# A change to a kernel

A Trainium2 kernel in raw Bass. Each change is traced through the code before it is run; then its result is given, and at the end why.

## The inputs

From the reference program:

~~~python
D_MODEL = 1024
BATCH = 1
SEQ = 512
DEPTH = 2
CHUNK = 64
Q_BLOCK = 128
N_A_LAYERS = DEPTH // 2
N_B_LAYERS = DEPTH - N_A_LAYERS
RWKV_HEAD = 64
RWKV_HEADS = D_MODEL // RWKV_HEAD
DECAY_LORA = 64
ICLR_LORA = 64
GATE_LORA = 160
LNX_EPS = 64e-5
MLA_HEADS = 16
QK_NOPE = 64
QK_ROPE = 32
V_HEAD = 64
Q_LORA = 384
KV_LORA = 256
ROPE_THETA = 10000.0
NEG_INF = -1e30
D_FF = 2816
CONV_W = 3
NORM_EPS = 1e-6
DEPTH_2 = 1
POOL_WIDTH = 512
POOL_WINDOWS = (2, 4, 8, 16)
N_POOL_GROUPS = len(POOL_WINDOWS)
POOL_GROUP = POOL_WIDTH // N_POOL_GROUPS
N_Q_HEADS = 8
N_KV_HEADS = 2
HEAD_DIM = 64
Q_GROUP = N_Q_HEADS // N_KV_HEADS
Q_WIDTH = N_Q_HEADS * HEAD_DIM
KV_WIDTH = N_KV_HEADS * HEAD_DIM
WINDOW = 128
BLOCK = 128
N_BRANCHES = 2
IN_WIDTH = POOL_WIDTH + Q_WIDTH + 2 * KV_WIDTH + N_BRANCHES * D_MODEL
D_FF_2 = ((8 * D_MODEL + 3 * 256 - 1) // (3 * 256)) * 256
EPS = 1e-6
_drawn_inputs = setup_inputs
def setup_inputs(seed=0):
    out = dict(first_inputs(seed))
    for name, value in second_inputs(seed + 1).items():
        if name != "x":
            out[name + "_2"] = value
    return out
def setup_inputs(seed=0):
    import zlib
    import numpy as np
    out = dict(_drawn_inputs(seed))
    spreads = {}
    factors = {'ffn_conv_b': 6.281,
     'a_w1': 8.0,
     'a_w2': 8.0,
     'norm_mix_2': 4.552,
     'pool_scale_2': 5.578,
     'sink_2': 64.0,
     'norm_ffn_2': 2.993}
    for name, (base, spread) in spreads.items():
        noise = np.random.default_rng([zlib.crc32(name.encode()), seed]).standard_normal(out[name].shape)
        drawn = base * np.exp(spread * noise) if base else spread * noise
        out[name] = __import__('jax').numpy.asarray(drawn.astype(out[name].dtype))
    for name, factor in factors.items():
        out[name] = (out[name] * factor).astype(out[name].dtype)
    return out
~~~

## The kernel

This version passes the check below. Parts that the changes do not touch are left out, as marked.

~~~python
from contextlib import ExitStack
import numpy as np
import concourse.bass as bass
from concourse import mybir
F32 = mybir.dt.float32
F32R = mybir.dt.float32r
ALU = mybir.AluOpType
ACT = mybir.ActivationFunctionType
AX = mybir.AxisListType
P = 128
T = 512
D = 1024
DT = D // P
TT = T // P
HEAD = 64
CHUNK = 64
NCH = T // CHUNK
# ... lines 18 to 20 left out
SLOTS = 4
# ... lines 22 to 41 left out
VEC, NVEC = columns([("norm_g", 64), ("mu", 48), ("kv_norm", 8), ("kv_a_norm", 2), ("q_norm", 3), ("norm_mix", 8),
# ... lines 43 to 75 left out
PHASES = phase_list()
ORDER = [p[0] for p in PHASES]
UNITS = {p[0]: p[1] for p in PHASES}
KS = {p[0]: p[2] for p in PHASES}
BY_SLOT = ("mix",)
# ... lines 81 to 91 left out
START = starts()
FOLLOWS = dict(zip(ORDER, ORDER[1:] + ["end"]))
NORM_AT = {}
_first = 0
for _i, (_name, _n) in enumerate([("n_mix", 8), ("n_wo", 8), ("n_f0", 8), ("n_f0out", 8), ("n_mla", 8), ("n_ckv", 2),
                                  ("n_cq", 3), ("n_ow", 8), ("n_f1", 8), ("n_f1out", 8), ("n_in", 8), ("n_f2", 8),
                                  ("n_final", 8)]):
    NORM_AT[_name] = (_i, _first, _n)
    _first += _n
NORMED_AT, _first = {}, 0
for _name, _n in (("f0", 8), ("kv", 8), ("q", 8), ("ckv", 2), ("cq", 3), ("f1", 8), ("in", 8), ("f2", 8)):
    NORMED_AT[_name] = (_first, _n)
    _first += _n
LATE_NORM = {"f0": ("norm_g", 16), "f1": ("norm_g", 48), "f2": ("norm_ffn", 0)}
SCALED_AT, _first = {}, 0
# ... lines 107 to 112 stand in the diff
V_MIX = 2
def tiles_of(name, i, r):
    return HEAD_TILES[(SLOTS * i + r) % 3] if name == "heads" else KS[name][r]
def head_unit(u):
    return u % SLOTS, START["heads"][u % SLOTS] + u // SLOTS
def over_units(eng, name, body, ahead=None, peel=0):
    n, first = UNITS[name], START[name]
    def one(i, r):
        if ahead is not None:
            v = r + LEAD
            ahead(name, i + v // SLOTS, v % SLOTS, first[v % SLOTS] + i + v // SLOTS)
        body(i, r, first[r] + i)
    main = 0 if name in STRAIGHT else max(n - (LEAD if ahead is not None else 0), 0) // SLOTS
    for i in range(peel):
        for r in range(SLOTS):
            one(i, r)
    if main > 1:
        with eng.Fori(peel, main) as i:
            for r in range(SLOTS):
                one(i, r)
    elif main == 1:
        for r in range(SLOTS):
            one(0, r)
    for u in range(SLOTS * main, n):
        if ahead is not None:
            g = FLAT.index((name, u)) + LEAD
            if g < len(FLAT) and (FLAT[g][0] == name or name not in FENCES):
                ahead_of(ahead, g)
        body(u // SLOTS, u % SLOTS, first[u % SLOTS] + u // SLOTS)
# ... lines 142 to 147 left out
def build(nc, dram, out_d):
    with ExitStack() as ctx:
# ... lines 150 to 156 left out
        ROW = T * 4
# ... lines 158 to 160 left out
        opnd = {n: (at(f"{n}_hi", [P, DT, T], o, F32R), at(f"{n}_lo", [P, DT, T], o + 8 * ROW, F32R))
# ... lines 162 to 168 left out
        vecs = at("vecs", [P, NVEC], place(NVEC * 4))
        omu = at("one_minus_mu", [P, 48], place(192))
        tmp = [at(f"tmp{i}", [P, T], place(ROW)) for i in range(2)]
        sq = [at(f"sq{i}", [P, T], place(ROW)) for i in range(2)]
        STD0 = place(ROW)
        std = at("std", [P, T], STD0)
        rstd = at("rstd", [P, T], place(ROW))
        G0 = place(ROW + 32)
        G1 = place(ROW)
        gpad, gconv = at("gpad", [P, T + 2], G0), at("gconv", [P, T], G1)
        gact = sq
        def const(name, rows=slice(0, P), lo=0, hi=None):
            a, n = CONST[name] if name in CONST else LATE[name]
            return (consts if name in CONST else late)[rows, a + lo:a + (n if hi is None else hi)]
        def column(buf, a, j, rows=slice(0, P)):
            return buf[rows, a + j:a + j + 1] if isinstance(j, int) else buf[rows, bass.ds(j + a, 1)]
        def vec(name, j, rows=slice(0, P)):
            return column(vecs, VEC[name][0], j, rows)
# ... lines 187 to 190 left out
        hp = at("hp", [P, DT, T + 1], M0)
# ... lines 192 to 215 left out
        gain = scratch("gain", (P, NCH, HEAD))
# ... lines 217 to 246 left out
        bank = [ctx.enter_context(nc.psum_tensor(f"bank{b}", [P, T], F32)) for b in range(8)]
        def signals(text):
            return [ctx.enter_context(nc.semaphore(n)) for n in text.split()]
# ... lines 250 to 257 stand in the diff
            "mix_base mix_tmp mix_high mix_low zeroed")
        (gate_padded, conv0, conv_done, gate_act, act_scaled, hid_tmp, hid_high) = signals(
            "gate_padded conv0 conv_done gate_act act_scaled hid_tmp hid_high")
        v_loaded = [ctx.enter_context(nc.semaphore(f"v_loaded{i}")) for i in range(2)]
        (lora_loaded, lora_done, prep_step, near_ready, norm_step, ends_copied, sigw_ready, agate_ready, ggate_ready, ksq_ready, vs_ready,
         cum_ready, ksum_ready, knorm_ready, decay_ready, invdec_ready, adec_ready, bdec_ready,
         kdec_ready, rdec_ready, rkr_ready, rkrsum_ready, bonus_ready) = signals(
# ... lines 265 to 279 left out
        (pool_loaded, pool_win, pool_dev, pool_done, pool_tmp, pool_high, pool_low, v2_done, v2_ready,
         q2_copied, s2_done, s2_biased, max2, bias2_ready, sink2_done, den2, inv2, p2_ready, p2t_done,
         p2t_ready, o2_done, ya_high, ya_low, mix_b, merged_tmp, merged_high) = signals(
            "pool_loaded pool_win pool_dev pool_done pool_tmp pool_high pool_low v2_done v2_ready q2_copied "
            "s2_done s2_biased max2 bias2_ready sink2_done den2 inv2 p2_ready p2t_done p2t_ready o2_done "
            "ya_high ya_low mix_b merged_tmp merged_high")
        def score_bank(p, n):
            return 6 if (p, n) == (0, 1) else 4 - 4 * p + n
# ... lines 288 to 293 stand in the diff
            for s in range(SLOTS):
                eng.wait_ge(bank_free[s], START[FOLLOWS[name]][s])
        def read_down(act, name, dst, r):
# ... lines 297 to 308 left out
        def _(sp):
            for j in range(DT):
                sp.dma_start(x[:, j, :], dram["x"][:, j, :]).then_inc(x_loaded, 16)
                if j == 1:
                    sp.dma_start(consts[:, :], dram["consts"]).then_inc(const_loaded, 16)
                    sp.dma_start(vecs[:, :], dram["vecs"]).then_inc(const_loaded, 16)
            def load(name):
                def body(i, r, c):
                    n = tiles_of(name, i, r)
                    src = dram[f"{name}{r}"][bass.ds(i, 1)] if name in BY_SLOT else dram[name][bass.ds(SLOTS * i + r, 1)]
# ... lines 319 to 350 left out
            sp.dma_start(x[:, :, :], dram["x"]).then_inc(x_back, 16)
            sp.dma_start(late[:, :], dram["late"]).then_inc(const_loaded, 16)
            for p in range(2):
                for e in range(2):
                    sp.dma_start(kf[e][p][QK:QK + TT, :], dram["mask_k"]).then_inc(const_loaded, 16)
                sp.dma_start(qf[0][p][QK:QK + TT, :], dram["mask_q"]).then_inc(const_loaded, 16)
# ... lines 357 to 382 left out
        def _(act):
# ... lines 384 to 388 left out
            def square(name, source, j):
                i, first, n = NORM_AT[name]
                if j >= 2:
                    act.wait_ge(sq_used, first - i + j - 1)
                act.activation(sq[(first + j) % 2][:, :], source(j), ACT.Square).then_inc(sq_ready, 1)
            def root_mean(name):
                i, first, n = NORM_AT[name]
# ... lines 396 to 402 stand in the diff
                    ready(j)
                    square(name, source, j)
                root_mean(name)
            def gained(name, j):
                vecs_at, first = LATE_NORM[name]
                act.activation(opnd["a"][0][:, j, :], x[:, j, :], ACT.Copy, scale=vec(vecs_at, first + j))\
# ... lines 409 to 415 left out
            def square_units(phase, name, source, read=None, tag=None):
                def body(i, r, c):
# ... lines 418 to 426 left out
            def normed(name, dst):
                first, n = NORMED_AT[name]
                for j in range(n):
                    act.wait_ge(normed_tmp, SCALED_AT[name] + j + 1)
                    act.activation(dst[0][:, j, :], tmp[j % 2][:, :], ACT.Copy).then_inc(normed_high, 1)
            def x_updated(name):
                return lambda j: act.wait_ge(x_ready, RESID_AT[name] + j + 1)
            def mix_base_of(phase, j, par):
                act.activation(sq[par][:, :], tile(hp, j, 1, T + 1), ACT.Copy,
                               scale=column(omu, MIXES[phase][1] * DT, j)).then_inc(mix_base, 1)
            def mix_high_of(phase, j, par):
                q, _, dst = MIXES[phase]
                act.wait_ge(mix_tmp, j + (q * DT + 1))
                act.activation(tile(opnd[dst][0], j), tmp[par][:, :], ACT.Copy).then_inc(mix_high, 1)
# ... lines 441 to 452 left out
            def read_out(name, write, mix=None):
                def body(i, r, c):
                    act.wait_ge(unit_done[r], c + 1)
                    write(i, r).then_inc(bank_free[r], 1)
                    if mix is not None:
                        mix_tile(mix, SLOTS * i + r, r % 2)
                    if name == "r":
                        v_base_of(SLOTS * i + r)
                over_units(act, name, body, high)
            act.wait_ge(const_loaded, 32)
# ... lines 463 to 469 stand in the diff
            mix_tiles("a1")
            def read_lora(i, r, c):
# ... lines 472 to 482 left out
            def prep_inputs(q):
                act.wait_ge(lora_loaded, q * 32 + 32)
                act.activation(k_sq[:, :], tile(k_t, q), ACT.Square, scale=tv("k_k")).then_inc(ksq_ready, 1)
# ... lines 486 to 488 left out
            def prep_norm(q):
                act.wait_ge(ksum_ready, q + 1)
                act.activation(k_norm[:, :], bank[7][:, :], ACT.Sqrt).then_inc(knorm_ready, 1)
# ... lines 492 to 496 left out
            def prep_decay(q, first=False):
# ... lines 498 to 501 left out
                act.activation(decay[:, :, 1:CHUNK + 1], c3, ACT.Exp, scale=-DECAY_C).then_inc(decay_ready, 1)
                act.activation(inv_decay[:, :], cum[:, :], ACT.Exp, scale=DECAY_C).then_inc(invdec_ready, 1)
# ... lines 504 to 519 left out
            def deviation_root(j):
# ... lines 521 to 523 left out
                act.activation(y_std[:, :], bank[7][:, :], ACT.Sqrt, bias=const("lnx_eps")).then_inc(ystd_ready, 1)
# ... lines 525 to 568 left out
            for j in range(DT):
                act.activation(opnd["a"][0][:, j, :], z_t[:, j, :], ACT.Copy).then_inc(z_high, 1)
# ... lines 571 to 574 left out
            def ffn(tag):
                for p, kt in enumerate(PARTS):
                    hidden = HIDDEN_AT[tag] + sum(PARTS[:p])
                    def gate_up(i, r, c):
                        h = 2 * i + (hidden + r // 2)
                        if r % 2 == 0:
                            act.wait_ge(bank_free[r], c + 1)
                            if tag == "f2":
                                act.wait_ge(hid_tmp, h)
                                act.activation(gact[0][:, :], gconv[:, :], ACT.Silu).then_inc(gate_act, 1)
                            else:
# ... lines 586 to 588 left out
                                act.activation(gconv[:, :], gpad[:, 2:T + 2], ACT.Identity,
                                               scale=column(vecs, base + 2, 4 * ft), bias=column(vecs, base + 3, 4 * ft))\
                                    .then_inc(gate_padded, 1)
                        else:
                            if tag != "f2":
                                act.wait_ge(conv_done, h + 1)
                                act.wait_ge(hid_tmp, h)
                                act.activation(gact[0][:, :], gconv[:, :], ACT.Gelu_apprx_tanh).then_inc(gate_act, 1)
# ... lines 597 to 611 left out
            norm("n_ckv", lambda j: down_kv[:, j, :], lambda j: act.wait_ge(bank_free[j], START["kvd"][j] + 1))
            normed("ckv", ckv)
            over_units(act, "qd", lambda i, r, c: read_down(act, "qd", down_q, r), high)
            norm("n_cq", lambda j: down_q[:, j, :], lambda j: act.wait_ge(bank_free[j], START["qd"][j] + 1))
# ... lines 616 to 652 left out
            def output_high(i):
                act.wait_ge(ot_done, i + 1)
                act.activation(opnd["a"][0][:, i, :], bank[3][:, :], ACT.Copy).then_inc(o_high, 1)
# ... lines 656 to 687 left out
            def read_in(i, r, c):
# ... lines 689 to 692 left out
                elif u < 8:
                    act.activation(q2[:, u - 4, :], bank[r][:, :], ACT.Copy, scale=HEAD ** -0.5).then_inc(bank_free[r], 1)
# ... lines 695 to 697 left out
            for g in range(4):
                act.wait_ge(pool_done, g + 1)
                act.wait_ge(pool_low, g)
                act.activation(tmp[0][:, :], bank[4][:, :], ACT.Copy, scale=vec("pool_scale", g)).then_inc(pool_tmp, 1)
                act.wait_ge(pool_tmp, g + 1)
                act.activation(yp[0][:, g, :], tmp[0][:, :], ACT.Copy).then_inc(pool_high, 1)
# ... lines 704 to 730 left out
            def mix(i, r, c):
# ... lines 732 to 735 left out
                if r == SLOTS - 1:
                    act.wait_ge(merged_tmp, i + 1)
                    act.activation(tile(opnd["c"][0], i), tmp[0][:, :], ACT.Copy).then_inc(merged_high, 1)
# ... lines 739 to 743 left out
        def _(dve):
            def low(name, i, r, c):
                n = tiles_of(name, i, r)
                dve.wait_ge(w_high[r], c + 1)
# ... lines 748 to 758 stand in the diff
                dve.scalar_tensor_tensor(opnd["a"][1][:, j, :], x[:, j, :], vec(vecs_at, first + j),
                                         opnd["a"][0][:, j, :].bitcast(F32), ALU.mult, ALU.subtract)\
                    .then_inc(normed_low, 1)
# ... lines 762 to 768 stand in the diff
                    if tag and j:
                        gained_low(tag, j - 1)
                if tag:
                    gained_low(tag, DT - 1)
# ... lines 773 to 779 stand in the diff
                scale(0)
                for j in range(n):
                    if j + 1 < n:
                        if j >= 1:
                            dve.wait_ge(normed_low, first + j)
                        scale(j + 1)
                    dve.wait_ge(normed_high, first + j + 1)
                    dve.tensor_tensor(dst[1][:, j, :], tmp[j % 2][:, :], dst[0][:, j, :].bitcast(F32),
                                      ALU.subtract).then_inc(normed_low, 1)
            def mix_tmp_of(phase, j, par):
                q, which, _ = MIXES[phase]
                dve.wait_ge(mix_base, j + (q * DT + 1))
                dve.scalar_tensor_tensor(tmp[par][:, :], tile(hp, j, 0, T), column(vecs, VEC["mu"][0] + which * DT, j),
                                         sq[par][:, :], ALU.mult, ALU.add).then_inc(mix_tmp, 1)
# ... lines 794 to 801 left out
            def mix_tiles(phase):
                first = MIXES[phase][0] * DT
                if first:
                    dve.wait_ge(mix_low, first)
                mix_tmp_of(phase, 0, 0)
                for j in range(DT):
                    if j + 1 < DT:
                        if j:
                            dve.wait_ge(mix_low, first + j)
                        mix_tmp_of(phase, j + 1, (j + 1) % 2)
                    mix_low_of(phase, j, j % 2)
            def v_mix_of(j):
                dve.wait_ge(v_based, j + 1)
                dve.scalar_tensor_tensor(tile(v_mix, j), tile(hp, j, 0, T), column(vecs, VEC["mu"][0] + V_MIX * DT, j),
                                         tile(v_mix, j), ALU.mult, ALU.add).then_inc(v_mixed, 1)
            def mixing(name, mix):
                def body(i, r, c):
                    mix_tile(mix, SLOTS * i + r, r % 2)
                    if name == "r":
                        v_mix_of(SLOTS * i + r)
                over_units(dve, name, body, low)
            dve.memset(hp[:, :, 0:1], 0.0).then_inc(h_ready, 1)
# ... lines 824 to 833 stand in the diff
            mix_tiles("r")
            mixing("r", "k")
            mixing("k", "w1")
# ... lines 837 to 859 left out
            def prep_mix(q):
                dve.wait_ge(lora_loaded, q * 32 + 32)
                dve.tensor_scalar(omka, tv("k_a"), -1.0, 1.0, ALU.mult, ALU.add).then_inc(prep_step, 1)
# ... lines 863 to 865 left out
            def prep_inverse(q, n):
                dve.wait_ge(prep_step, step(q, "kclamp"))
                dve.reciprocal(quarter(k_inv, n), quarter(k_clamp, n)).then_inc(prep_step, 1)
# ... lines 869 to 872 left out
            def prep_factor(q):
                dve.wait_ge(agate_ready, q + 1)
                dve.wait_ge(prep_step, step(q, "omka"))
                dve.tensor_scalar(k_fac[:, :], a_gate[:, :], tv("k_a"), omka, ALU.mult, ALU.add).then_inc(prep_step, 1)
# ... lines 877 to 931 left out
            def output_root(j, n):
                dve.wait_ge(ystd_ready, j + 1)
                dve.reciprocal(quarter(y_rstd, n), quarter(y_std, n)).then_inc(norm_step, 1)
# ... lines 935 to 941 left out
            def output_bonus(j):
                dve.wait_ge(norm_step, j * 7 + 6)
                dve.wait_ge(bonus_ready, j + 1)
                dve.tensor_tensor(y_n[:, :], y_dev[:, :], tile(k_t, j), ALU.add).then_inc(norm_step, 1)
# ... lines 946 to 949 left out
            def core(j, ahead=True):
# ... lines 951 to 1000 left out
                for h in range(2):
                    dve.tensor_tensor(halves(chunks(trans), h), halves_of(1 - h), half, ALU.add).then_inc(tr_ready, 1)
# ... lines 1003 to 1018 left out
                for ch in range(1, NCH - 1):
                    dve.wait_ge(carried, j * (NCH - 2) + ch)
                    dve.scalar_tensor_tensor(states[:, ch + 1, :], bank[ch % 2][:, 0:HEAD], ends[:, ch, 0:1],
                                             gain[:, ch, :], ALU.mult, ALU.add).then_inc(state_ready, 1)
# ... lines 1023 to 1056 left out
            dve.wait_ge(x_back, 16)
            residual("w_o", ("norm_g", 8), "f0")
            root("n_f0")
            def ffn(tag):
                for p, kt in enumerate(PARTS):
                    hidden = HIDDEN_AT[tag] + sum(PARTS[:p])
                    def gate_up(i, r, c):
                        h = 2 * i + (hidden + r // 2)
                        if r % 2 == 0:
# ... lines 1066 to 1078 stand in the diff
                            dve.scalar_tensor_tensor(gconv[:, :], gpad[:, 1:T + 1], column(vecs, base + 1, 4 * ft),
                                                     gconv[:, :], ALU.mult, ALU.add).then_inc(conv0, 1)
                            dve.wait_ge(conv0, h + 1)
                            dve.scalar_tensor_tensor(gconv[:, :], gpad[:, 0:T], column(vecs, base, 4 * ft),
# ... lines 1083 to 1089 stand in the diff
                            dve.tensor_tensor(tmp[par][:, :], gact[0][:, :], bank[r][:, :], ALU.mult)\
                                .then_inc(hid_tmp, 1)
                            dve.wait_ge(hid_high, h + 1)
                            t = 2 * i + r // 2
                            dve.tensor_tensor(tile(opnd["b"][1], t), tmp[par][:, :], tile(opnd["b"][0], t).bitcast(F32),
                                              ALU.subtract).then_inc(bank_free[r], 1)
                    def read_down_proj(i, r, c):
# ... lines 1097 to 1101 left out
                        else:
                            ins = dve.tensor_tensor(dst, dst, bank[r][:, :], ALU.add)
                            ins.then_inc(bank_free[r], 1)
                    over_units(dve, f"{tag}gu{p}", gate_up, low)
                    if p:
                        wait_evacuated(dve, f"{tag}dn{p - 1}")
                    over_units(dve, f"{tag}dn{p}", read_down_proj, low)
                wait_evacuated(dve, f"{tag}dn{len(PARTS) - 1}")
# ... lines 1110 to 1116 stand in the diff
            root("n_mla")
            dve.wait_ge(const_loaded, 16 * LOADS)
            normed("kv", x_tile, ("kv_norm", 0), opnd["a"])
            normed("q", x_tile, ("norm_g", 32), opnd["b"])
            rope_a, rope_b = gconv, gpad
            TOP, BOTTOM = slice(0, HEAD), slice(HEAD, P)
            def rotate(b):
                dve.tensor_tensor(rope_a[BOTTOM, :], b[TOP, :], const("cossin", TOP), ALU.mult).then_inc(rope_term, 1)
# ... lines 1125 to 1169 left out
            def output_scaled(i):
                dve.wait_ge(exp_done, 8 * i + 8)
                dve.reciprocal(stat[:, 32:40], sums_of(i)).then_inc(o_norm_step, 1)
                dve.wait_ge(o_norm_step, 2 * i + 1)
                dve.wait_ge(o_done, i + 1)
                dve.tensor_tensor(o_tok[:, :, :], bank[2][:, :].rearrange("p (t n) -> p t n", t=8),
                                  stat[:, 32:40].unsqueeze(2).broadcast_to([P, 8, HEAD]), ALU.mult).then_inc(o_norm_step, 1)
# ... lines 1177 to 1208 left out
            output_low(PAIRS - 1)
            over_units(dve, "o_w", lambda i, r, c: None, low)
            root("n_ow")
# ... lines 1212 to 1218 stand in the diff
            root("n_in")
            normed("in", x_tile, ("norm_mix", 0), opnd["a"])
            dve.memset(z2[:, :, 0:PAD], 0.0).then_inc(zeroed, 1)
# ... lines 1222 to 1228 stand in the diff
                k = 1
                while k < w:
                    dst = win[(wins + 0) % 2]
                    dve.tensor_tensor(dst[:, 0:length - k], src[:, 0:length - k], src[:, k:length], ALU.add)\
# ... lines 1233 to 1235 left out
                    src, length, k = dst, length - k, 2 * k
# ... lines 1237 to 1239 left out
                dve.tensor_scalar(dev2[:, :], src[:, o:o + T], 1.0 / w, None, ALU.mult).then_inc(pool_win, 1)
                wins += 1
                dve.wait_ge(pool_win, wins)
                for e, lo in enumerate((0, T - PAD)):
                    a = (2 * g + e) * PAD
                    dve.tensor_tensor(dev2[:, lo:lo + PAD], src[:, o + lo:o + lo + PAD],
                                      const("inv_count", lo=a, hi=a + PAD), ALU.mult).then_inc(pool_win, 1)
# ... lines 1247 to 1252 left out
            with dve.Fori(0, 4) as j:
                def biased(t):
                    p, n, o = t % 2, t // 2, 8 * (t % 4)
                    lo, hi = max(n - 1, 0), min(n + 2, TT)
# ... lines 1257 to 1261 left out
                    dve.scalar_tensor_tensor(buf[:, 0:w], const("absdist", lo=off0, hi=off0 + w),
                                             column(consts, CONST["slope"][0] + 4 * p, j), bank[t % 4][:, 0:w],
                                             ALU.mult, ALU.add).then_inc(s2_biased, 1)
# ... lines 1265 to 1269 left out
                def divided(t):
# ... lines 1271 to 1277 left out
                    dve.reciprocal(stat[:, o + 6:o + 7], stat[:, o + 5:o + 6]).then_inc(inv2, 1)
# ... lines 1279 to 1290 left out
            def mix(i, r, c):
# ... lines 1292 to 1296 left out
                if r == SLOTS - 1:
                    for s in (2, 3):
                        dve.wait_ge(bank_free[s], i + (START["mix"][s] + 1))
                    dve.tensor_tensor(tmp[0][:, :], gates[2][:, :], gates[3][:, :], ALU.add).then_inc(merged_tmp, 1)
# ... lines 1301 to 1304 left out
            def add_out(i, r, c):
                t = SLOTS * i + r
                dve.wait_ge(unit_done[r], c + 1)
                dve.tensor_tensor(tile(x, t), tile(x, t), bank[r][:, :], ALU.add).then_inc(bank_free[r], 1)
            over_units(dve, "out", add_out, low)
            for j in range(DT):
                gained_low("f2", j)
            root("n_f2")
            wait_evacuated(dve, "out")
# ... lines 1314 to 1324 stand in the diff
                    pe.wait_ge(w_split[r], c + 1)
                    pe.wait_ge(bank_free[r], c)
                    for k in range(kt):
                        if norm_in is not None and isinstance(i, int) and i == 0 and r == 0:
                            sum_squares(norm_in, k)
                        if ready is not None and (r == 0 or name == "lora"):
                            ready(r, k)
                        for n, (w, a) in enumerate(((w_hi, hi), (w_lo, hi), (w_hi, lo))):
                            mm = pe.matmul(bank[r][:, :], w[r][:, k, :], a[:, k, :],
                                           start=(k == 0 and n == 0), stop=(k == kt - 1 and n == 2))
# ... lines 1335 to 1356 stand in the diff
            def normed(name):
# ... lines 1358 to 1363 stand in the diff
            dense("lora", lambda r: opnd["bab"[min(r, 2)]],
                  lambda r, k: pe.wait_ge(mix_low, (MIXES["w1"][0] + min(r, 2)) * DT + k + 1))
            wait_evacuated(pe, "lora")
# ... lines 1367 to 1369 left out
            def key_norms(q):
                pe.wait_ge(ksq_ready, q + 1)
                pe.matmul(bank[7][:, :], const("head_ones"), k_sq[:, :], start=True, stop=True).then_inc(ksum_ready, 1)
# ... lines 1373 to 1393 left out
            def bonus_sums(q):
                pe.wait_ge(agate_ready, q + 1)
                pe.wait_ge(rkr_ready, q + 1)
                pe.matmul(bank[7][:, :], const("head_ones"), rkr[:, :], start=True, stop=True).then_inc(rkrsum_ready, 1)
# ... lines 1398 to 1430 left out
            def mean_of(j):
                pe.wait_ge(y_ready, j * 2 + 2)
                pe.matmul(bank[7][:, :], const("head_mean"), y_t[:, :], start=True, stop=True).then_inc(mean_done, 1)
            def variance_of(j):
                pe.wait_ge(devsq_ready, j + 1)
                pe.matmul(bank[7][:, :], const("head_mean"), y_sq[:, :], start=True, stop=True).then_inc(var_done, 1)
            def core(j, ahead=True):
# ... lines 1438 to 1508 left out
                for h in range(2):
                    for c in range(TT):
                        for p in range(2):
                            dst = bank[6 + h][HP[p], cols(c, HEAD)]
                            pe.matmul(dst, b_nat[HP[h], c, HP[p]], u_nat[HP[h], c, HP[p]], start=True, stop=False,
                                      skip_group_check=True)
                            mm = pe.matmul(dst, k_nat[HP[h], c, HP[p]], v_nat[HP[h], c, HP[p]], start=False, stop=True,
                                           skip_group_check=True)
# ... lines 1517 to 1520 left out
                for src, scores in ((u_nat, rb), (v_nat, rk)):
                    for c in range(TT):
                        for h in range(2):
                            for p in range(2):
                                mm = pe.matmul(bank[Y_BANKS[h]][HP[p], cols(c, CHUNK)], src[HP[h], c, HP[p]],
                                               scores[p][HP[h], c, :], start=(c == 0 and src is u_nat), stop=False,
                                               skip_group_check=True)
# ... lines 1528 to 1532 left out
                for ch in range(1, NCH):
# ... lines 1534 to 1545 left out
                    for p in range(2):
                        mm = pe.matmul(bank[Y_BANKS[ch % 2]][HP[p], cols(ch // 2, CHUNK)], before[HP[p], at_ch, :],
                                       r_hat[HP[p], cols(ch, CHUNK)], start=False, stop=(ch >= NCH - 2),
                                       skip_group_check=True)
# ... lines 1550 to 1565 left out
            pe.wait_ge(tile_done, DT)
            dense("w_o", lambda r: opnd["a"], lambda r, k: pe.wait_ge(z_low, k + 1), norm_of="n_wo")
            def ffn(tag):
# ... lines 1569 to 1575 stand in the diff
                    dense(f"{tag}dn{p}", lambda r: opnd["b"], hidden_low,
# ... lines 1577 to 1585 stand in the diff
                pe.wait_ge(normed_low, NORMED_AT["ckv"][0] + 2)
                for e, tok in enumerate(V_ORDER):
                    if n:
                        pe.wait_ge(vt_free if e < TT - 1 else bank_free[0],
                                   e + 1 if e < TT - 1 else START["vt"][0] + 1)
                    elif tok < 3:
                        pe.wait_ge(bank_free[tok], START["vt"][tok])
                    for k in range(2):
                        for first, (w, a) in enumerate(((w_hi, ckv[0]), (w_lo, ckv[0]), (w_hi, ckv[1]))):
                            mm = pe.matmul(bank[tok][:, :], a[:, k, cols(tok)],
                                           w[r][:, TT * k:TT * (k + 1), :].rearrange("p g n -> p (g n)"),
                                           start=(k == 0 and first == 0), stop=(k == 1 and first == 2))
# ... lines 1598 to 1603 stand in the diff
                if step >= len(HEAD_STEPS):
                    return
                u, k = HEAD_STEPS[step]
                r, c = head_unit(u)
                hi, lo = ckv if u % 3 == 0 else cq
# ... lines 1609 to 1666 left out
            pe.wait_ge(const_loaded, 16 * LOADS)
# ... lines 1668 to 1680 left out
                    turn_output(i - 1)
            weighted(8 * PAIRS - 1)
            turn_output(PAIRS - 1)
# ... lines 1684 to 1689 stand in the diff
            for c in range(TT):
                mm = pe.transpose(bank[5][:, cols(c)], v2[:, cols(c)], const("ident"))
            mm.then_inc(v2_done, 1)
# ... lines 1693 to 1699 left out
            with pe.Fori(0, 4) as j:
                pe.wait_ge(q2_copied, j + 1)
                pe.wait_ge(ya_low, j)
                def scores2(t):
                    p, n = t % 2, t // 2
                    lo, hi = max(n - 1, 0), min(n + 2, TT)
# ... lines 1706 to 1709 left out
                def weighted(t):
                    p, n = t % 2, t // 2
                    lo, hi = max(n - 1, 0), min(n + 2, TT)
# ... lines 1713 to 1736 left out
            dense("out", lambda r: opnd["c"], lambda r, k: pe.wait_ge(mix_b, k + 1), norm_of="n_f2")
# ... lines 1738 to 1784 left out
def lay_out(v):
# ... lines 1786 to 1790 left out
        per_tile(v["norm_g"]), per_tile(v["a_mu"][0]), per_tile(v["kv_norm_g"]), per_tile(v["kv_a_norm_g"]),
# ... lines 1792 to 1807 left out
    def ffn(tag, gate, up, down):
        g, u = units_of(gate), units_of(up)
        gu = np.stack([g, u], 1)
        first = 0
# ... lines 1812 to 1844 left out
def kernel(**inputs):
# ... lines 1846 to 1849 left out
    dram = {n: nc.dram_tensor(f"in_{n}", a.shape, F32, kind="ExternalInput").ap() for n, a in arrays.items()}
# ... lines 1851 to 1855 left out
~~~

## The check

Each version is built for the chip and then run in the instruction-level simulator with its race detector on. The run must end, and the outputs must be finite and agree with the reference within bounds. A version can fail by a data race, a semaphore race, a deadlock, NaN or inf, wrong values, a read of memory that it has not written, or a refusal by the build. The simulator fills memory that was never written with NaN and refuses most reads of bytes that still belong to an earlier tile. The race detector takes semaphore waits and drains, with what follows from them, as order. Queue order serves between TensorE's matmuls and transposes, except in the row-tile case below; on another engine it does not order a compute instruction's write after an earlier compute instruction's read, whatever the distance. It also counts as data races, when nothing orders them, two engines on one PSUM bank and 32-partition quadrant, reads included; two matmuls from different row tiles of one tiling mode into one bank and quadrant; and two Pool instructions in which different Q7 cores both read or both write the same 16 partitions, the cores being counted from each operand's start partition. A wait on an engine's compute instruction covers its earlier compute instructions. Most reads of SBUF or PSUM bytes last written under another tensor's name are refused, padding included.

## Change 1, to the kernel above

~~~diff
--- before.py
+++ after.py
@@ -107,6 +107,10 @@
 for _name, (_, _n) in NORMED_AT.items():
     SCALED_AT[_name] = _first
     _first += 0 if _name in LATE_NORM else _n
+SPREAD_AT, _first = {}, 0
+for _name in NORM_AT:
+    SPREAD_AT[_name] = _first + 1
+    _first += 1 + int(_name in ("n_f0", "n_f1", "n_f2"))
 RESID_AT = {"w_o": 0, "f0": 8, "o_w": 16, "f1": 24}
 HIDDEN_AT = {"f0": 0, "f1": FT, "f2": 2 * FT}
 MIXES = {"r": (0, 0, "b"), "k": (1, 1, "a"), "w1": (2, 3, "b"), "a1": (3, 4, "a"), "g1": (4, 5, "b")}
@@ -250,8 +254,8 @@
         w_loaded, w_high, w_split, unit_done, bank_free = (
             [ctx.enter_context(nc.semaphore(f"{n}{s}")) for s in range(SLOTS)]
             for n in ("w_loaded", "w_high", "w_split", "unit_done", "bank_free"))
-        (const_loaded, x_loaded, x_back, sq_ready, sq_used, sum_ready, std_ready, rstd_ready, omu_ready) = signals(
-            "const_loaded x_loaded x_back sq_ready sq_used sum_ready std_ready rstd_ready omu_ready")
+        (const_loaded, x_loaded, x_back, sq_ready, sq_used, sum_ready, std_ready, rstd_ready, rstd_spread) = signals(
+            "const_loaded x_loaded x_back sq_ready sq_used sum_ready std_ready rstd_ready rstd_spread")
         (resid_tmp, x_ready, normed_tmp, normed_high, normed_low, h_ready, out_ready, out_stored) = signals(
             "resid_tmp x_ready normed_tmp normed_high normed_low h_ready out_ready out_stored")
         (mix_base, mix_tmp, mix_high, mix_low, zeroed) = signals(
@@ -288,6 +292,9 @@
         def half_blocks(ap, lv, odd):
             pairs = ap.rearrange("p (b two s) -> p b two s", two=2, s=2 ** lv)
             return pairs[:, :, odd, :]
+        std_tok, rstd_tok = std[:, 0:TT], std[:, 8:8 + TT]
+        def spread_bank(name):
+            return 5 + NORM_AT[name][0] % 2
         def fixed_wait(eng):
             eng.wait_ge(const_loaded, 32)
         def wait_evacuated(eng, name):
@@ -396,7 +403,7 @@
                 act.wait_ge(sum_ready, i + 1)
                 if i:
                     act.wait_ge(rstd_ready, i)
-                act.activation(std[:, :], bank[7][:, :], ACT.Sqrt, scale=1.0 / (n * P),
+                act.activation(std_tok, bank[7][:, 0:TT], ACT.Sqrt, scale=1.0 / (n * P),
                                bias=const("eps")).then_inc(std_ready, 1)
             def norm(name, source, ready):
                 for j in range(NORM_AT[name][2]):
@@ -463,7 +470,7 @@
             norm("n_mix", lambda j: x[:, j, :], lambda j: act.wait_ge(x_loaded, 16 * DT))
             start_ahead(high, "r")
             act.wait_ge(h_ready, DT + 1)
-            act.wait_ge(omu_ready, 1)
+            act.wait_ge(zeroed, 2)
             mix_tiles("r")
             read_out("r", lambda i, r: act.activation(tile(r_t, SLOTS * i + r), bank[r][:, :], ACT.Copy), "k")
             read_out("k", lambda i, r: act.activation(tile(k_t, SLOTS * i + r), bank[r][:, :], ACT.Copy), "w1")
@@ -748,11 +755,17 @@
                 dve.wait_ge(unit_done[r], c)
                 dve.tensor_tensor(w_lo[r][:, 0:n, :], raw[r][:, 0:n, :], w_hi[r][:, 0:n, :].bitcast(F32),
                                   ALU.subtract).then_inc(w_split[r], 1)
+            scale_by = [None]
             def root(name):
                 i = NORM_AT[name][0]
                 dve.wait_ge(std_ready, i + 1)
-                dve.reciprocal(rstd[:, :], std[:, :]).then_inc(rstd_ready, 1)
-                dve.wait_ge(rstd_ready, i + 1)
+                dve.reciprocal(rstd_tok, std_tok).then_inc(rstd_ready, 1)
+                dve.wait_ge(rstd_spread, SPREAD_AT[name])
+                scale_by[0] = bank[spread_bank(name)]
+                if name in ("n_f0", "n_f1", "n_f2"):
+                    dve.tensor_copy(rstd[:, :], scale_by[0][:, :]).then_inc(rstd_spread, 1)
+                    dve.wait_ge(rstd_spread, SPREAD_AT[name] + 1)
+                    scale_by[0] = rstd
             def gained_low(name, j):
                 vecs_at, first = LATE_NORM[name]
                 dve.wait_ge(normed_high, NORMED_AT[name][0] + j + 1)
@@ -762,7 +775,7 @@
             def residual(name, gain, tag=None):
                 for j in range(DT):
                     k = RESID_AT[name] + j
-                    dve.scalar_tensor_tensor(tmp[j % 2][:, :], m[:, j, :], vec(gain[0], gain[1] + j), rstd[:, :],
+                    dve.scalar_tensor_tensor(tmp[j % 2][:, :], m[:, j, :], vec(gain[0], gain[1] + j), scale_by[0][:, :],
                                              ALU.mult, ALU.mult).then_inc(resid_tmp, 1)
                     dve.wait_ge(resid_tmp, k + 1)
                     dve.tensor_tensor(x[:, j, :], x[:, j, :], tmp[j % 2][:, :], ALU.add).then_inc(x_ready, 1)
@@ -773,7 +786,7 @@
             def normed(name, src, gain, dst):
                 first, n = NORMED_AT[name]
                 def scale(j):
-                    dve.scalar_tensor_tensor(tmp[j % 2][:, :], src(j), vec(gain[0], gain[1] + j), rstd[:, :],
+                    dve.scalar_tensor_tensor(tmp[j % 2][:, :], src(j), vec(gain[0], gain[1] + j), scale_by[0][:, :],
                                              ALU.mult, ALU.mult).then_inc(normed_tmp, 1)
                 if first:
                     dve.wait_ge(normed_low, first)
@@ -824,10 +837,10 @@
             dve.memset(decay[:, :, 0:1], 1.0).then_inc(zeroed, 1)
             dve.wait_ge(const_loaded, 32)
             mu0 = VEC["mu"][0]
-            dve.tensor_scalar(omu[:, :], vecs[:, mu0:mu0 + 48], -1.0, 1.0, ALU.mult, ALU.add).then_inc(omu_ready, 1)
+            dve.tensor_scalar(omu[:, :], vecs[:, mu0:mu0 + 48], -1.0, 1.0, ALU.mult, ALU.add).then_inc(zeroed, 1)
             root("n_mix")
             for j in range(DT):
-                dve.scalar_tensor_tensor(hp[:, j, 1:T + 1], x[:, j, :], vec("norm_g", j), rstd[:, :],
+                dve.scalar_tensor_tensor(hp[:, j, 1:T + 1], x[:, j, :], vec("norm_g", j), scale_by[0][:, :],
                                          ALU.mult, ALU.mult).then_inc(h_ready, 1)
             start_ahead(low, "r")
             dve.wait_ge(h_ready, DT + 1)
@@ -1066,13 +1079,13 @@
                             dve.wait_ge(unit_done[r], c + 1)
                             if tag == "f2":
                                 dve.wait_ge(gate_act, h)
-                                dve.tensor_tensor(gconv[:, :], bank[r][:, :], rstd[:, :], ALU.mult)\
+                                dve.tensor_tensor(gconv[:, :], bank[r][:, :], scale_by[0][:, :], ALU.mult)\
                                     .then_inc(bank_free[r], 1)
                                 return
                             ft = 2 * i + (sum(PARTS[:p]) + r // 2)
                             base = VEC["conv"][0] + (0 if tag == "f0" else FT * 4)
                             dve.wait_ge(conv_done, h)
-                            dve.tensor_tensor(gpad[:, 2:T + 2], bank[r][:, :], rstd[:, :], ALU.mult)\
+                            dve.tensor_tensor(gpad[:, 2:T + 2], bank[r][:, :], scale_by[0][:, :], ALU.mult)\
                                 .then_inc(bank_free[r], 1)
                             dve.wait_ge(gate_padded, h + 1)
                             dve.wait_ge(bank_free[r], c + 1)
@@ -1083,7 +1096,7 @@
                                                      gconv[:, :], ALU.mult, ALU.add).then_inc(conv_done, 1)
                         else:
                             dve.wait_ge(gate_act, h + 1)
-                            dve.tensor_tensor(gact[0][:, :], gact[0][:, :], rstd[:, :], ALU.mult).then_inc(act_scaled, 1)
+                            dve.tensor_tensor(gact[0][:, :], gact[0][:, :], scale_by[0][:, :], ALU.mult).then_inc(act_scaled, 1)
                             dve.wait_ge(unit_done[r], c + 1)
                             dve.wait_ge(act_scaled, h + 1)
                             par = (r // 2) % 2
@@ -1110,7 +1123,7 @@
             def x_tile(j):
                 return x[:, j, :]
             dve.memset(gpad[:, 0:2], 0.0).then_inc(zeroed, 1)
-            dve.wait_ge(zeroed, 2)
+            dve.wait_ge(zeroed, 3)
             ffn("f0")
             root("n_f0out")
             residual("f0", ("norm_g", 24))
@@ -1212,7 +1225,7 @@
             residual("o_w", ("norm_g", 40), "f1")
             root("n_f1")
             dve.memset(gpad[:, 0:2], 0.0).then_inc(zeroed, 1)
-            dve.wait_ge(zeroed, 3)
+            dve.wait_ge(zeroed, 4)
             ffn("f1")
             root("n_f1out")
             residual("f1", ("norm_g", 56))
@@ -1222,7 +1235,7 @@
             dve.memset(z2[:, :, PAD + T:ZW], 0.0).then_inc(zeroed, 1)
             over_units(dve, "in", lambda i, r, c: None, low)
             wait_evacuated(dve, "in")
-            dve.wait_ge(zeroed, 5)
+            dve.wait_ge(zeroed, 6)
             wins = 0
             for g, w in enumerate(POOL_W):
                 src, length = z2[:, g, :], ZW
@@ -1314,11 +1327,11 @@
             ffn("f2")
             root("n_final")
             for j in range(DT):
-                dve.scalar_tensor_tensor(x[:, j, :], x[:, j, :], vec("norm_final", j), rstd[:, :],
+                dve.scalar_tensor_tensor(x[:, j, :], x[:, j, :], vec("norm_final", j), scale_by[0][:, :],
                                          ALU.mult, ALU.mult).then_inc(out_ready, 1)
         @block.tensor
         def _(pe):
-            def dense(name, operand, ready=None, then=None, norm_of=None, norm_in=None):
+            def dense(name, operand, ready=None, then=None, norm_of=None, norm_in=None, spread_in=None):
                 def body(i, r, c):
                     hi, lo = operand(r)
                     kt = KS[name][r]
@@ -1335,22 +1348,33 @@
                     mm.then_inc(unit_done[r], 1)
                     if then is not None:
                         then(i, r)
+                    if spread_in is not None and isinstance(i, int) and i == 0 and r == 0:
+                        spread(spread_in)
                     if norm_of is not None and SLOTS * i + r:
                         sum_squares(norm_of, SLOTS * i + r - 1)
                 if norm_of is None:
-                    over_units(pe, name, body, peel=int(norm_in is not None))
+                    over_units(pe, name, body, peel=int(spread_in is not None))
                 else:
                     for u in range(UNITS[name]):
                         body(u // SLOTS, u % SLOTS, START[name][u % SLOTS] + u // SLOTS)
                     sum_squares(norm_of, UNITS[name] - 1)
+                    if norm_of != "n_f2":
+                        spread(norm_of)
             def sum_squares(name, j):
                 i, first, n = NORM_AT[name]
                 if i and j == 0:
                     pe.wait_ge(std_ready, i)
                 pe.wait_ge(sq_ready, first + j + 1)
-                mm = pe.matmul(bank[7][:, :], const("ones"), sq[(first + j) % 2][:, :], start=(j == 0),
-                               stop=(j == n - 1))
+                for b in range(TT):
+                    mm = pe.matmul(bank[7][:, b:b + 1], sq[(first + j) % 2][:, b * P:(b + 1) * P], const("ones", hi=1),
+                                   start=(j == 0 and b == 0), stop=(j == n - 1), skip_group_check=True)
                 mm.then_inc(sum_ready if j == n - 1 else sq_used, 1)
+            def spread(name):
+                pe.wait_ge(rstd_ready, NORM_AT[name][0] + 1)
+                for b in range(TT):
+                    mm = pe.matmul(bank[spread_bank(name)][:, b * P:(b + 1) * P],
+                                   rstd_tok[:, b:b + 1].broadcast_to([P, P]), const("ident"), start=True, stop=True)
+                mm.then_inc(rstd_spread, 1)
             def norm(name):
                 for j in range(NORM_AT[name][2]):
                     sum_squares(name, j)
@@ -1358,6 +1382,7 @@
                 return lambda r, k: pe.wait_ge(normed_low, NORMED_AT[name][0] + k + 1)
             pe.wait_ge(const_loaded, 32)
             norm("n_mix")
+            spread("n_mix")
             for phase in ("r", "k"):
                 q, _, src = MIXES[phase]
                 dense(phase, lambda r: opnd[src], lambda r, k: pe.wait_ge(mix_low, q * DT + k + 1))
@@ -1569,7 +1594,8 @@
                 for p, kt in enumerate(PARTS):
                     hidden = HIDDEN_AT[tag] + sum(PARTS[:p])
                     dense(f"{tag}gu{p}", lambda r: opnd["a"], normed(tag),
-                          norm_in={"f0": "n_f0", "f1": "n_f1"}.get(tag) if p == 0 else None)
+                          norm_in={"f0": "n_f0", "f1": "n_f1"}.get(tag) if p == 0 else None,
+                          spread_in="n_" + tag if p == 0 else None)
                     def hidden_low(r, k):
                         s = 1 + 2 * (k % 2)
                         pe.wait_ge(bank_free[s], START[f"{tag}gu{p}"][s] + k // 2 + 1)
@@ -1577,9 +1603,10 @@
                           norm_of={"f0": "n_f0out", "f1": "n_f1out", "f2": "n_final"}[tag] if p == len(PARTS) - 1 else None)
             ffn("f0")
             norm("n_mla")
+            spread("n_mla")
             dense("kvd", lambda r: opnd["a"], normed("kv"))
             norm("n_ckv")
-            dense("qd", lambda r: opnd["b"], normed("q"))
+            dense("qd", lambda r: opnd["b"], normed("q"), spread_in="n_ckv")
             def values(n):
                 r, c = n, START["vt"][n]
                 pe.wait_ge(w_split[r], c + 1)
@@ -1598,6 +1625,8 @@
                     mm.then_inc(vt_done if e < TT - 1 else unit_done[r], 1)
                     if n == 0 and e < 3:
                         sum_squares("n_cq", e)
+                    elif n == 0:
+                        spread("n_cq")
             values(0)
             values(1)
             def fill(step):
@@ -1684,6 +1713,7 @@
             dense("o_w", lambda r: opnd["a"], lambda r, k: pe.wait_ge(o_low, k + 1), norm_of="n_ow")
             ffn("f1")
             norm("n_in")
+            spread("n_in")
             dense("in", lambda r: opnd["a"], normed("in"))
             pe.wait_ge(pool_loaded, 16)
             wait_evacuated(pe, "in")
~~~

### Trace

1. Hunks in order.
- Module: `SPREAD_AT` gives each norm a target on `rstd_spread`, with one extra for n_f0, n_f1, n_f2.
- Signals: `omu_ready` goes, `rstd_spread` comes.
- Helpers: `std_tok` is std columns 0:4, `rstd_tok` std columns 8:12, `spread_bank` is 5 or 6.
- ACT: `root_mean` reads bank 7 columns 0:4; the wait on `omu_ready` becomes `zeroed` 2.
- DVE: `root` takes a reciprocal of 4 columns, waits for the spread, sets `scale_by`, and copies to `rstd` for three norms. `residual`, `normed`, the hp loop, `gate_up` and the final loop read `scale_by[0]`.
- `zeroed` targets 2, 3, 5 become 3, 4, 6.
- PE: `dense` gains `spread_in`; `peel` now follows it; `sum_squares` has four one-column matmuls; `spread` is new.
- Calls: spread after n_mix, n_mla, n_in; `spread_in` on the gu0 phases and on "qd"; n_cq spread in `values(0)`.

2. Are the `zeroed` counts right? The decay memset gives 1, omu 2, first gpad memset 3 (`wait_ge(zeroed, 3)`), second 4, and the two z2 memsets 6. All these increments are on DVE in program order. ACT's `wait_ge(zeroed, 2)` therefore needs the omu write. The counts agree.

3. Does `sum_squares` still accumulate properly? The stationary operand is `sq[...][:, b * P:(b + 1) * P]`, 128 by 128; the moving operand is `const("ones", hi=1)`, 128 by 1; the output is 128 by 1 at column b. The start flag is set only at j=0, b=0. The Trainium skill states that a first matmul clears the written bits of the whole bank in its quadrants, and that a later matmul without the flag overwrites where the bit is clear. So b=1..3 at j=0 overwrite and j≥1 adds. A start flag on each b would also have been harmless only at j=0; the code avoids that question. `sq_used` moves on the last of the four, and matmuls complete in program order, so the square buffer is not freed early.

4. Does `spread` give the right layout? With lhsT[k, m] = rstd[k] and rhs the identity, out[m, n] = rstd[n] for the 128 tokens of block b. Each b has start=True but nothing accumulates across b, so cleared bits do no harm. Output is 512 fp32, one bank. The Trainium skill does not say anything against a step of 0 in the stationary operand.

5. Can `rstd_tok` be overwritten while PE reads it? DVE holds in `dve.wait_ge(rstd_spread, SPREAD_AT[name])` until the last spread matmul, so the next `reciprocal` comes after. ACT rewrites `std_tok`, other columns, after `rstd_ready` reaches i. Whatever else may lie at `STD0` is in left-out lines.

6. Are the `rstd_spread` targets right for the early norms? n_mix 1, n_wo 2, n_f0 3 (copy makes 4), n_f0out 5, n_mla 6, n_ckv 7, n_cq 8. PE's spread plus the DVE copy give these one at a time, if each spread is issued exactly once.

7. Banks: n_mix uses 5, n_wo 6, n_f0 5, n_f0out 6, n_mla 5, n_ckv 6, n_cq 5. Each spread waits `rstd_ready` of its own norm, a DVE instruction after every earlier DVE read, and that one waited for ACT's Sqrt. The older readers of the bank are therefore covered. DVE operands: `scalar_tensor_tensor` with x or m in SBUF and one PSUM tensor is within the one-PSUM-input rule. In `gate_up`, bank[r] times `scale_by[0]` would be two PSUM inputs, but there `scale_by[0] = rstd` in SBUF, set by the copy.

8. How does `peel` behave with the gu0 phases? `over_units` first runs `for i in range(peel): for r in range(SLOTS): one(i, r)`, then `Fori(peel, main)` if main > 1. The earlier kernel peeled f0gu0 and f1gu0 in the same way, and f2 uses the same `PARTS`. The f2 phase has the same trip structure. Spread at i=0, r=0 is issued once there.

9. How does it behave with "qd"? `dense("qd", ..., spread_in="n_ckv")` has norm_of None, so `over_units(pe, "qd", body, peel=1)`. The unit count: Q_LORA is 384, so three tiles; `norm("n_cq", ...)` has n=3 and waits `bank_free[j]` for `START["qd"][j] + 1`, one unit per slot 0, 1, 2. So n=3. PE passes no `ahead`, so `main = max(3, 0) // 4 = 0`, and 0 also if the name is in STRAIGHT. The peel loop has no guard on main: it runs r = 0, 1, 2, 3. Then `for u in range(SLOTS * main, n)` runs u = 0, 1, 2 again. Before the change peel was 0 here.

10. What happens in the peel pass? Let S_r be `START["qd"][r]`.
- r=0: waits `w_split[0]` S_0+1, multiplies, `unit_done[0]` becomes S_0+1, then `spread("n_ckv")` lets DVE go on.
- r=1, r=2: likewise.
- r=3: `pe.wait_ge(w_split[3], S_3 + 1)`. There is no qd unit in slot 3, so the splits done for earlier phases total S_3. Only a later phase's slot-3 unit can raise it. If `KS["qd"]` had only three entries, `KS[name][r]` would raise at build instead; `phase_list` is left out.

11. Can that later split come? "vt" uses slots 0 and 1 (`r, c = n, START["vt"][n]` for n = 0, 1). The next slot-3 unit is heads u=3 (`head_unit`: u % 4). DVE's `low` has `dve.wait_ge(unit_done[r], c)` before it splits. heads u=0 sits in slot 0 with c = S_0+2, as qd and vt each take one unit there. `unit_done[0]` is S_0+1 while PE stands at r=3, and vt is issued later on PE. If DVE takes units in the order that `FLAT` names, heads u=0 stands ahead of u=3, and DVE stops there. PE waits for DVE, DVE for PE.

12. If the r=3 wait were somehow met, u=0 would rerun: `w_split[0]` and `bank_free[0]` at S_0 are already met, so PE would rewrite bank 0, and `spread` would rewrite bank 6. So this path repeats a unit and is likely a fault, not a pass.

13. Remaining places: n_cq's spread follows e=3 of `values(0)`, after all three `sum_squares("n_cq", e)`, and its `rstd_ready` 7 comes from DVE's root, so it is issued once. n_in and n_final follow the pattern of step 7. These add no fault seen in the printed lines.

14. Weighing: the unguarded peel of a three-unit phase is met on every schedule. PE should stop at the slot-3 unit that does not exist, so a deadlock is the forecast; an index error at build comes next, then the rerun of step 12 if the wait were satisfied.

Verdict before the run: it deadlocks (chance of passing: 4 in 100).

### Result

The version deadlocked.

~~~text
DeadlockException: Deadlock detected!
simulate(): machine quiescent with 9 timeline(s) still parked — deadlock:
  Core 0: ACT waits for PE, PE waits for DVE, DVE waits for ACT.
  The program has branches, so an instruction said to be still to come may never run.
  Core 0: ACT is stuck at I-2923 (Activation, kernel.py:400): sq_used (Sem124) is 36 and must be >= 37. PE I-15417 (Matmult, kernel.py:1369) would add 1, but comes 115 instructions after I-15288, where PE is stuck; 43 more instructions would add to it.
  Core 0: PE is stuck at I-15288 (EventSemaphore, just before kernel.py:1346): w_split3 (Sem111) is 24 and must be >= 25. DVE I-6981 (TensorTensor, kernel.py:756) would add 1, but comes 16 instructions after I-6955, where DVE is stuck; 37 more instructions would add to it.
  Core 0: DVE is stuck at I-6955 (Reciprocal, kernel.py:762): std_ready (Sem126) is 6 and must be >= 7. ACT I-2926 (Activation, kernel.py:406) would add 1, but comes 2 instructions after I-2923, where ACT is stuck; 6 more instructions would add to it.
  Core 0: PL is stuck at I-19582 (EventSemaphore, just after kernel.py:388): barrier_Pool_Activation_PE_DVE_SP_gather (Sem96) is 0 and must be >= 4. SP I-19579 (Drain, just after kernel.py:376) would add 1, but comes 265 instructions after I-641, where SP is stuck; 3 more instructions w
~~~

## Trying a fix

Steps 9 and 10 found this: the peel of "qd", which has three units, also runs r=3. PE's wait for w_split3 at 25, against 24, is that absent unit. DVE waits for std_ready 7 and ACT for sq_used 37, both behind the n_cq sums in `values(0)`.

~~~diff
--- before.py
+++ after.py
@@ -128,5 +128,5 @@
         body(i, r, first[r] + i)
     main = 0 if name in STRAIGHT else max(n - (LEAD if ahead is not None else 0), 0) // SLOTS
-    for i in range(peel):
+    for i in range(min(peel, main)):
         for r in range(SLOTS):
             one(i, r)
@@ -135,5 +135,5 @@
             for r in range(SLOTS):
                 one(i, r)
-    elif main == 1:
+    elif main == 1 and not peel:
         for r in range(SLOTS):
             one(0, r)
~~~

For "qd", main is 0, so nothing is peeled. The tail runs units 0, 1 and 2 once with integer indices, and `spread("n_ckv")` still follows unit 0. Phases with main above 1 keep their peel; a single trip no longer runs twice. PE can then reach `values(0)` and the n_cq sums. The remaining risk is a later fault that the stop hid: the n_f2 spread inside f2gu0, or left-out users of banks 5 and 6. Chance of passing: 77 in 100.

The patched version passed the check.

The run confirms that "qd" needs no peel and that the two risks named in the forecast, the n_f2 spread and the left-out users of banks 5 and 6, gave no failure; it was not run on a chip. The patch cures the fault and gives up nothing of the change. `elif main == 1 and not peel` is not proven: no printed phase is shown to have a peel and a single trip.

## Why change 1 failed

The rule comes from the code: a wait must count a unit that exists, so a peeled round has to be bounded by the phase's unit count. Before the change `peel=int(norm_in is not None)` kept "qd" out, since only the first gate phases of f0 and f1 were given `norm_in`. On a chip the same semaphore waits could not be met either, so it would hang (not run).

The trace in hindsight. The forecast was right. Steps 9 and 10 decided it. The message settles step 10's doubt: `KS["qd"]` raised no index error at build.

Step 11 has a false link: "heads u=0 stands ahead of u=3, and DVE stops there". DVE stopped earlier, in the `reciprocal` of `root`, with ACT as the third member of the circle. That link rested on the left-out `FLAT` order.

Step 3 is false in "would also have been harmless only at j=0": a start flag at b=1 clears the bank's bits, so j=1 would overwrite column 0 and lose its j=0 sum.

Step 12's rerun was not run; the patched version does not peel "qd", so its units are not repeated there.

To carry over. When a phase newly gets a peeled first round over all slots, compare its unit count with the number of slots: with fewer units than slots, a peel loop not bounded by that count waits for units that do not exist, and the tail after it would repeat the real ones.
